# A change to a kernel

A Trainium2 kernel in Tile. Each change is traced through the code before it is run; then its result is given, and at the end why.

## The inputs

From the reference program:

~~~python
D_MODEL = 1024
BATCH = 1
SEQ = 256
DEPTH = 1
CHUNK = 64
Q_BLOCK = 128
EPS = 1e-6
MLA_HEADS = 8
MLA_NOPE = 64
MLA_ROPE = 32
MLA_QK = MLA_NOPE + MLA_ROPE
MLA_V = 64
MLA_Q_LORA = 384
MLA_KV_LORA = 256
ROPE_THETA = 10000.0
DIFF_HEADS = 4
DIFF_HEAD_DIM = 64
DIFF_V = 2 * DIFF_HEAD_DIM
REL_BUCKETS = 32
REL_MAX_DIST = 128
MIX_WIDTH = MLA_HEADS * MLA_V + DIFF_HEADS * DIFF_V
IN_WIDTHS = (MLA_Q_LORA, MLA_KV_LORA, MLA_ROPE,
             DIFF_HEADS * 2 * DIFF_HEAD_DIM, DIFF_HEADS * 2 * DIFF_HEAD_DIM, DIFF_HEADS * DIFF_V)
IN_WIDTH = sum(IN_WIDTHS)
IN_SPLITS = np.cumsum(IN_WIDTHS)[:-1].tolist()
N_GROUPS = 4
EXPERTS_PER_GROUP = 4
N_EXPERTS = N_GROUPS * EXPERTS_PER_GROUP
TOP_K = 2
D_EXPERT = 512
DEPTH_2 = 2
N_META = 16
CHUNK_2 = 128
PAD = CHUNK_2 - N_META
CONV_A_WIDTH = D_MODEL
CONV_A_K = 3
SSD_HEAD_DIM = 64
SSD_HEADS = D_MODEL // SSD_HEAD_DIM
SSD_INNER = SSD_HEADS * SSD_HEAD_DIM
SSD_GROUPS = 4
SSD_STATE = 128
SSD_CONV_K = 4
RET_HEADS = 4
def setup_inputs(seed=0):
    out = dict(first_inputs(seed))
    for name, value in second_inputs(seed + 1).items():
        if name != "x":
            out[name + "_2"] = value
    return out
def setup_inputs(seed=0):
    import zlib
    import numpy as np
    out = dict(_drawn_inputs(seed))
    spreads = {}
    factors = {'mla_cq_g': 8.0,
     'mla_ckv_g': 3.457,
     'mla_q_g': 7.144,
     'mla_k_g': 6.988,
     'diff_q_g': 4.896,
     'diff_k_g': 6.652,
     'b_rg': 22.204,
     'b_re': 45.457,
     'ssd_conv_b_2': 2.92,
     'ssd_norm_2': 31.898,
     'norm_ffn_post_2': 3.184,
     'diff_subln_g': 3.257,
     'norm_mix_post_2': 2.767}
    for name, (base, spread) in spreads.items():
        noise = np.random.default_rng([zlib.crc32(name.encode()), seed]).standard_normal(out[name].shape)
        drawn = base * np.exp(spread * noise) if base else spread * noise
        out[name] = __import__('jax').numpy.asarray(drawn.astype(out[name].dtype))
    for name, factor in factors.items():
        out[name] = (out[name] * factor).astype(out[name].dtype)
    return out
~~~

## The kernel

This version passes the check below. Parts that the changes do not touch are left out, as marked.

~~~python
import math
from contextlib import ExitStack
import numpy as np
import concourse.bass as bass
import concourse.bacc as bacc
import concourse.tile as tile
from concourse import mybir
from concourse._compat import with_exitstack
from concourse.bass_utils import run_bass_kernel_spmd as _run
F32 = mybir.dt.float32
F32R = mybir.dt.float32r
BF16 = mybir.dt.bfloat16
I32 = mybir.dt.int32
AF = mybir.ActivationFunctionType
ALU = mybir.AluOpType
AX = mybir.AxisListType
P = 128
D = 1024
KD = D // P
SEQ = 256
META = 16
T2 = SEQ + META
# ... lines 23 to 27 left out
def _chunks(w, per):
    k, f = w.shape
    kt, mt = k // P, f // P
    a = w.reshape(kt, P, mt // per, per, P).transpose(2, 1, 3, 0, 4)
    return np.ascontiguousarray(a).reshape(mt // per, P, per * kt * P)
def _cols(v):
# ... lines 34 to 39 stand in the diff
CC = {}
def _pack_cols(parts, index):
    at = 0
    out = []
    for name, a in parts:
        assert a.shape[0] == P and a.ndim == 2, name
        index[name] = (at, a.shape[1])
        at += a.shape[1]
        out.append(a)
    return np.ascontiguousarray(np.concatenate(out, axis=1))
def _rows(a, n=P):
    r = np.zeros((n, a.shape[1]), a.dtype)
    r[: a.shape[0]] = a
    return r
def _consts():
    p = np.arange(P)
    f32 = np.float32
    ident = np.eye(P, dtype=f32)
    tri = (p[:, None] <= p[None, :]).astype(f32)
    uinc = -(p[:, None] >= p[None, :]).astype(f32)
    later = (p[:, None] > p[None, :]).astype(f32)
# ... lines 61 to 66 stand in the diff
    m_sb = np.concatenate([strict, zero, strict], axis=1)
    t = np.arange(T2)
    m_sb0 = np.where((t[None, :] <= (p % 32)[:, None]) | ((p % 32)[:, None] >= META), NEG, 0.0).astype(f32)
    m_ssd = np.concatenate([causal, causal], axis=1)
    half = np.where((p[:, None] < 64) & (p[None, :] >= 64), NEG, 0.0).astype(f32)
    m_att = np.concatenate([half, zero, half], axis=1)
    inv = (np.float32(10000.0) ** (-np.arange(16, dtype=f32) / f32(16))).astype(f32)
    z64, h64 = np.zeros(64, f32), np.full(64, math.pi / 2, f32)
    i4 = np.concatenate([inv] * 4)
    k_inv = np.concatenate([i4, i4])
    k_ph = np.concatenate([h64, z64])
# ... lines 78 to 87 stand in the diff
    step = np.zeros((32, P), f32)
    for ki in range(4):
        for j in range(31):
# ... lines 91 to 93 left out
    thrc = np.tile(np.array(thr, f32), 4)[:, None]
    kblk = (p[:, None] // 32 == np.arange(4)[None, :]).astype(f32)
    first4 = np.broadcast_to(np.array([4.0, 3.0, 2.0, 1.0], f32)[None, :], (P, 4))
# ... lines 97 to 103 stand in the diff
    ang = (pos[None, :] * finv[:, None]).astype(f32)
    cosr, sinr = np.cos(ang).astype(f32), np.sin(ang).astype(f32)
    dec, dec0 = [], np.zeros((P, T2), f32)
    for h in range(4):
        lg = np.log(1.0 - 2.0 ** (-5.0 - h))
        c = np.arange(256)
        full = np.where(c[None, :] >= p[:, None], np.exp(lg * np.maximum(c[None, :] - p[:, None], 0)), 0.0) / 16.0
        dec.append(full.astype(f32))
        r = np.arange(META)
        dec0[32 * h:32 * h + META] = np.where(t[None, :] >= r[:, None], np.exp(lg * np.maximum(t[None, :] - r[:, None], 0)), 0.0) / 16.0
    m16 = _rows(np.where(np.arange(16)[None, :] < np.arange(16)[:, None], NEG, 0.0).astype(f32))
    sel = _rows((np.arange(16)[:, None] == np.arange(1024)[None, :] // 64).astype(f32))
    c2 = [("sel", sel), ("tri", tri), ("uinc", uinc), ("later", later), ("u32", u32), ("m16", m16), ("cos", cosr), ("sin", sinr), ("dec", np.concatenate(dec, axis=1)), ("dec0", dec0)]
    return c1, c2, cm
def pack(i):
# ... lines 119 to 124 stand in the diff
    posk = np.repeat(pos.reshape(64, 4).T, 32, axis=0)
    o["pos"] = np.ascontiguousarray(np.concatenate([posq, posk], axis=1))
    c1, c2, cm = _consts()
    kg = f["mla_k_g"][0]
    lam = np.zeros((P, 4), np.float32)
    for n, nm in enumerate(("lambda_q1", "lambda_k1", "lambda_q2", "lambda_k2")):
# ... lines 131 to 141 stand in the diff
        ("bias20", np.broadcast_to(bias20[None, :], (P, 20))),
        ("wr", np.concatenate([f["w_rg"][0], f["w_re"][0]], axis=1).reshape(KD, P, 20).transpose(1, 0, 2).reshape(P, KD * 20)),
    ]
    o["c1"] = _pack_cols(parts, C1)
# ... lines 146 to 148 left out
    per = []
    for l in range(2):
        q = []
        for n, nm in (("nmp", "norm_mix_pre_2"), ("nmo", "norm_mix_post_2"), ("nfp", "norm_ffn_pre_2"),
                      ("nfo", "norm_ffn_post_2"), ("ssdn", "ssd_norm_2"), ("cb", "ssd_conv_b_2")):
            q.append((n, _cols(f[nm][l])))
        for t in range(3):
            q.append((f"ca{t}", _cols(f["conv_a_2"][l, t])))
        for t in range(4):
            q.append((f"cw{t}", _cols(f["ssd_conv_w_2"][l, t])))
        q.append(("dsk", np.ascontiguousarray(np.repeat(f["ssd_d_2"][l], 64).reshape(8, P).T)))
        q.append(("dtb", _rows(f["ssd_dt_bias_2"][l][:, None])))
        q.append(("alog", _rows(f["ssd_a_log_2"][l][:, None])))
        o7 = 3 * D + D + 2048
        q.append(("wdt", f["w_in_2"][l][:, o7:o7 + 16].reshape(KD, P, 16).transpose(1, 0, 2).reshape(P, KD * 16)))
        per.append(_pack_cols(q, C2))
    o["cl"] = np.ascontiguousarray(np.stack(per))
    o["w_ada"] = _chunks(f["w_ada"][0], 2)
    wi = f["w_in"][0]
    cq, ckv = wi[:, :384], wi[:, 384:640]
    kpe, dq, dk, dv = wi[:, 640:672], wi[:, 672:1184], wi[:, 1184:1696], wi[:, 1696:2208]
# ... lines 170 to 176 stand in the diff
    o["w_o"] = _chunks(f["w_o"][0], 2)
    gu = np.stack([f["w_gate"][0], f["w_up"][0]], axis=1).reshape(NEXP, 2, 2, 4, P, 512)
    dn = f["w_down"][0].reshape(NEXP, 1, 4, P, 2, 512).transpose(0, 1, 4, 2, 3, 5)
    gud = [gu.reshape(NEXP, 4, 4, P, 512), dn.reshape(NEXP, 2, 4, P, 512)]
    o["w_moe"] = np.ascontiguousarray(np.concatenate(gud, axis=1).transpose(0, 1, 3, 2, 4)).reshape(NEXP, 6, P, 2048)
    for l in range(2):
        w = f["w_in_2"][l]
        at = np.cumsum([0, D, D, D, D, 2 * D, 16, D, D, D, D, D, D, D, 4 * D])
        ab, ac, ax, z, xbc, _, rq, rk, rv, rg, sq, sk, sv, gt = [w[:, at[j]:at[j + 1]] for j in range(14)]
        o[f"sb{l}"] = _chunks(np.concatenate([sv, mix(sq, sk)], axis=1), 2)
        def heads(*ws):
            return np.concatenate([a.reshape(D, 4, -1) for a in ws], axis=2).reshape(D, -1)
        o[f"ret{l}"] = _chunks(np.concatenate([rv, heads(rq, rk, rg)], axis=1), 2)
        o[f"ssd{l}"] = _chunks(heads(xbc[:, D:D + 512], xbc[:, D + 512:], xbc[:, :D], z), 2)
        o[f"cv{l}"] = _chunks(mix(ac, ax, ab), 2)
        o[f"gu{l}"] = np.concatenate([
            _chunks(mix(gt[:, n * D:(n + 1) * D], f["w_branch_2"][l, n]), 2) for n in (1, 3, 0, 2)], axis=0)
# ... lines 194 to 196 left out
        fo = f["w_ffn_out_2"][l].reshape(KFF, P, 4, 2, P).transpose(2, 1, 3, 0, 4)
        for n, (a, b) in enumerate(((0, 8), (8, 16), (16, 22))):
            o[f"fo{l}_{n}"] = np.ascontiguousarray(fo[:, :, :, a:b]).reshape(4, P, 2 * (b - a) * P)
    return o
@with_exitstack
def kernel_body(ctx, tc, a, out, dbg=None):
    nc = tc.nc
    PS = bass.MemoryType.PSUM
# ... lines 205 to 211 stand in the diff
    def mm(o, l, r, start, stop):
        nc.tensor.matmul(o, l, r, start=start, stop=stop, skip_group_check=True)
    def stt(o, in0, s, in1, op0, op1):
        V.scalar_tensor_tensor(o, in0, s, in1, op0, op1)
# ... lines 216 to 223 stand in the diff
        return raw
    def split(s, n_el, pool=None):
        wh = (pool or sp).tile([P, 1024], F32R, name="wh", tag="wh")
        wl = (pool or sp).tile([P, 1024], F32R, name="wl", tag="wl")
        act(wh[:, :n_el], s, AF.Copy)
        V.tensor_sub(wl[:, :n_el], s, wh[:, :n_el].bitcast(F32))
        return wh, wl
    def wstream(src, kt, per, n):
        unit = max(1, 8 // kt)
        for ci in range(n):
            raw = raw_in(src[ci], per * kt * P)
            for u in range(0, per, unit):
                nu = min(unit, per - u)
                n_el = nu * kt * P
                wh, wl = split(raw[:, u * kt * P:u * kt * P + n_el], n_el)
                for m in range(nu):
                    def wk(w_, m=m):
                        return lambda k: w_[:, (m * kt + k) * P:(m * kt + k + 1) * P]
                    yield wk(wh), wk(wl)
    def acc_fm(ps, wh, wl, kt, xh, xl, k0=0, start=True, stop=True, cols=None):
        c = cols or slice(0, P)
        for k in range(kt):
            mm(ps, wh(k)[:, c], xh[k0 + k], start and k == 0, False)
            mm(ps, wh(k)[:, c], xl[k0 + k], False, False)
        for k in range(kt):
            mm(ps, wl(k)[:, c], xh[k0 + k], False, stop and k == kt - 1)
    def acc_tm(ps, wh, wl, kt, xh, xl):
        first = True
        for j in range(2):
            t = slice(j * P, (j + 1) * P)
            o = ps[:, t]
            for k in range(kt):
                mm(o, xh[k][:, t], wh(k), first, False)
                first = False
                mm(o, xh[k][:, t], wl(k), False, False)
            for k in range(kt):
                mm(o, xl[k][:, t], wh(k), False, k == kt - 1)
# ... lines 261 to 268 stand in the diff
    nc.gpsimd.memset(nones, -1.0)
    eps = const.tile([P, 1], F32, name="eps")
    nc.gpsimd.memset(eps, EPS)
    identb = const.tile([P, P], BF16, name="identb")
    V.tensor_copy(identb, ident)
    def mk_hilo(pool, tag):
        def f(src, w):
            hi = pool.tile([P, T2], F32R, name=tag, tag=tag)[:, :w]
            lo = pool.tile([P, T2], F32R, name=tag, tag=tag)[:, :w]
            act(hi, src, AF.Copy)
            V.tensor_sub(lo, src, hi.bitcast(F32))
            return hi, lo
        return f
    def mk_rstd(scr):
        def f(ps, w, n, parts=P):
# ... lines 284 to 290 left out
        act(e, ps, AF.Exp, scale=-1.0)
        V.tensor_scalar(e, e, 1e18, 1.0, ALU.min, ALU.add)
        act(e, e, AF.Ln)
        act(e, e, AF.Exp, scale=-1.0)
        return e
    mod = mp.tile([P, 48], F32, name="mod")
    cs = mp.tile([P, 8], F32, name="cs")
    cls = []
    for l in range(2):
        cl = mp.tile([P, a["cl"].shape[2]], F32, name=f"cl{l}")
        cls.append(cl)
    gate = mp.tile([P, 2, 16], F32, name="gate")
    sel = mp.tile([P, 2, 16], F32, name="sel")
    cnt = mp.tile([1, 1], I32, name="cnt")
    x1 = []
    moe = ExitStack()
    hm = moe.enter_context(tc.tile_pool(name="hm", bufs=1))
    def hbig(n):
        return hm.tile([P, 1024], F32R, name=f"hb{n}", tag=f"hb{n}")
# ... lines 310 to 315 stand in the diff
    pg = front.enter_context(tc.tile_pool(name="pg", bufs=2, space=PS))
    py = front.enter_context(tc.tile_pool(name="py", bufs=4, space=PS))
    pn = front.enter_context(tc.tile_pool(name="pn", bufs=1, space=PS))
    pb = front.enter_context(tc.tile_pool(name="pb", bufs=1, space=PS))
    def scr(w, parts=P):
        return fs.tile([P, 384], F32, name="s", tag="s")[:parts, :w]
    def fsc(w, parts=P):
        return ff.tile([P, SEQ], F32, name="f", tag="f")[:parts, :w]
    def keep(tag, w=SEQ, dt=F32):
        return fp.tile([P, w], dt, name=tag, tag=tag)
    def psg(w=512):
        return pg.tile([P, 512], F32, name="g", tag="g")[:, :w]
    def psy(w=512):
        return py.tile([P, 512], F32, name="y", tag="y")[:, :w]
    def psn(w=512):
# ... lines 331 to 339 stand in the diff
    def sumsq(srcs, w, sc_, lhs=None):
        ps = psn(w)
        for n, s in enumerate(srcs):
            q = sc_(w)
            act(q, s, AF.Square)
            mm(ps, lhs if lhs is not None else ones, q, n == 0, n == len(srcs) - 1)
# ... lines 346 to 386 stand in the diff
        V.tensor_copy(rows, ps[:8])
        cp = psb(8)
        nc.tensor.transpose(cp, rows, ident[:8, :8])
        s = slice(group * 8, group * 8 + 8)
        V.tensor_tensor(mod[:, s], cp, k1("b_ada")[:, s], ALU.add)
        yield
    def chain(*gs):
        for g in gs:
            yield from g
    def take(g, n):
        for _ in range(n):
# ... lines 398 to 405 stand in the diff
    rs = rstd_f(sumsq(x, SEQ, fsc), SEQ, D)
    hb = [hbig(n) for n in range(4)]
    hh = [hb[k // 4][:, k % 4 * SEQ:(k % 4 + 1) * SEQ] for k in range(KD)]
    hl = [hb[2 + k // 4][:, k % 4 * SEQ:(k % 4 + 1) * SEQ] for k in range(KD)]
    for k in range(KD):
        t, u = fsc(SEQ), fsc(SEQ)
        stt(t, x[k], colA[:, k:k + 1], rs, ALU.mult, ALU.mult)
        act(u, t, AF.Identity, bias=sh1[:, k:k + 1])
        act(hh[k], u, AF.Copy)
# ... lines 415 to 421 stand in the diff
    V.tensor_scalar(kf, kf, -big, None, ALU.add)
    p1 = 6.28125
    p2 = float(np.array(int(np.float32(2 * math.pi - p1).view(np.int32)) & -4096, np.int32).view(np.float32))
    p3 = 2 * math.pi - p1 - p2
    for c in (p1, p2, p3):
        stt(ang, kf, -c, ang, ALU.mult, ALU.add)
    V.tensor_scalar(ang, ang, tr[:, 1:2], None, ALU.add)
    V.tensor_scalar(kf, ang, math.pi, -2 * math.pi, ALU.is_gt, ALU.mult)
    V.tensor_tensor(ang, ang, kf, ALU.add)
    V.tensor_scalar(ang, ang, 3.1415925, -3.1415925, ALU.min, ALU.max)
    sin = act(csk, ang, AF.Sin)
# ... lines 433 to 447 stand in the diff
    def bias_gen():
        for qt, n in ((0, 0), (1, 0), (1, 1)):
# ... lines 450 to 458 stand in the diff
            V.tensor_tensor(bias[:, o], bps, k1("m_att")[:, o].unsqueeze(2).broadcast_to([P, 128, 4]), ALU.add)
# ... lines 460 to 540 stand in the diff
        for m in range(4):
            ps = psg(SEQ)
            acc_tm(ps, *next(st), KD, hh, hl)
            for j in range(2):
                act(dvt[j][:, m * P:(m + 1) * P], ps[:, j * P:(j + 1) * P], AF.Copy)
            yield
        for m in range(4):
            for lst, col, nm in ((dqs, "dqg", "dq"), (dks, "dkg", "dk")):
                ps = psg(SEQ)
                acc_fm(ps, *next(st), KD, hh, hl)
                r = rstd_f(sumsq([ps], SEQ, fsc, k1("blk64")), SEQ, 64)
                t = keep(f"{nm}{m}")
                stt(t, ps, k1(col), r, ALU.mult, ALU.mult)
# ... lines 554 to 583 stand in the diff
        o = ops[64 * (h % 2):64 * (h % 2) + 64]
        mm(o[:, 0:128], mvt[0][:, h * 64:h * 64 + 64], t[:, 0:128], True, True)
        mm(o[:, 128:256], mvt[0][:, h * 64:h * 64 + 64], t[:, 128:256], True, False)
        mm(o[:, 128:256], mvt[1][:, h * 64:h * 64 + 64], t[:, 256:384], False, True)
        if h % 2:
            f = scr(SEQ)
            act(f, ops, AF.Copy)
# ... lines 591 to 609 stand in the diff
            s = psy(384)
            mm(s[:, 0:128], dqs[h][r_, 0:128], dks[h][r_, 0:128], True, True)
            mm(s[:, 128:384], dqs[h][r_, 128:256], dks[h][r_], True, True)
# ... lines 613 to 624 stand in the diff
        mm(o[:, 0:128], dvt[0][:, vs], t[:, 0:128], True, True)
        mm(o[:, 128:256], dvt[0][:, vs], t[:, 128:256], True, False)
        mm(o[:, 128:256], dvt[1][:, vs], t[:, 256:384], False, True)
        r = rstd_s(sumsq([o], SEQ, scr), SEQ, P)
# ... lines 629 to 645 stand in the diff
        mm(nps, ones, q, m == 0, m == KD - 1)
        x1.append(t)
        show(f"x1_{m}", t)
    rs = rstd_s(nps, SEQ, D)
    ht = [[hbig(2 * q + i).rearrange("p (j c) -> p j c", j=2) for i in range(2)] for q in range(2)]
    lg = psb(40).rearrange("p (j c) -> p j c", j=2)
    hts = []
    for k in range(KD):
        t, u = scr(SEQ), scr(SEQ)
        stt(t, x1[k], colA[:, 8 + k:9 + k], rs, ALU.mult, ALU.mult)
        act(u, t, AF.Identity, bias=sh2[:, k:k + 1])
        for j in range(2):
            mm(lg[:, j], u[:, j * P:(j + 1) * P], k1("wr")[:, k * 20:(k + 1) * 20], k == 0 and j == 0, k == KD - 1)
# ... lines 659 to 662 left out
        if k % 4 == 3:
            for j in range(2):
                hi, lo = ht[0][k // 4][:, j], ht[1][k // 4][:, j]
# ... lines 666 to 693 left out
    oh1, e2, oh2, gi, both = [w[:, :, 44 + 4 * n:48 + 4 * n] for n in range(5)]
# ... lines 695 to 724 left out
    def experts(s0, pre):
# ... lines 726 to 729 left out
        wr_ = mo.enter_context(tc.tile_pool(name=q + "w", bufs=1 if s0 else 5))
# ... lines 731 to 779 left out
        def gemm(ps, e, c0, nch, lhs, side=None):
            n = nch * 4
            for c in range(nch):
                raw = chunk(e, c0 + c)
                for u in range(2):
                    wh, wl = split(raw[:, u * 1024:(u + 1) * 1024], 1024, wr_)
# ... lines 786 to 793 left out
        def gate_up(e, st, side=None):
# ... lines 795 to 842 left out
        else:
# ... lines 844 to 849 left out
            for e in range(NEXP + 1):
                here, prev, more = e < NEXP, e > 0, e + 1 < NEXP
                th = het(e - 1, sts[e - 1]) if prev else none
# ... lines 853 to 865 left out
                if here:
                    sts[e]["side"] = w
                    next(gu)
# ... lines 869 to 874 left out
    with tc.If(over > P):
        yo, mo = experts(P, None)
        for k in range(KD):
            stt(x1[k], yo[k // 2][:, k % 2], g2[:, k:k + 1], x1[k], ALU.mult, ALU.add)
# ... lines 879 to 887 stand in the diff
    mo.close()
    moe.close()
    gn = ctx.enter_context(tc.tile_pool(name="gn", bufs=16))
    ga = ctx.enter_context(tc.tile_pool(name="ga", bufs=24))
    gy = ctx.enter_context(tc.tile_pool(name="gy", bufs=32))
    bs = ctx.enter_context(tc.tile_pool(name="bs", bufs=8))
    bf = ctx.enter_context(tc.tile_pool(name="bf", bufs=6))
    vp = ctx.enter_context(tc.tile_pool(name="vp", bufs=2))
    xp = ctx.enter_context(tc.tile_pool(name="xp", bufs=2))
    c2p = ctx.enter_context(tc.tile_pool(name="c2p", bufs=1))
    pg2 = ctx.enter_context(tc.tile_pool(name="pg2", bufs=3, space=PS))
    py2 = ctx.enter_context(tc.tile_pool(name="py2", bufs=4, space=PS))
# ... lines 900 to 902 left out
    def scr(w, parts=P):
        return bs.tile([P, 384], F32, name="s", tag="s")[:parts, :w]
    def fsc(w, parts=P):
        return bf.tile([P, T2], F32, name="f", tag="f")[:parts, :w]
    def psg(w=512):
        return pg2.tile([P, 512], F32, name="g", tag="g")[:, :w]
    def psy(w=512):
        return py2.tile([P, 512], F32, name="y", tag="y")[:, :w]
    def psn(w=512):
        return pn2.tile([P, 512], F32, name="n", tag="n")[:, :w]
# ... lines 913 to 916 left out
    rstd_f = mk_rstd(fsc)
    def sumsq(srcs, w, sc_):
        ps = psn(w)
        for n, s in enumerate(srcs):
            q = sc_(w)
            act(q, s, AF.Square)
            mm(ps, ones, q, n == 0, n == len(srcs) - 1)
        return ps
# ... lines 925 to 937 left out
    def layer(l, hs):
        first = l == 0
        q0 = 0 if first else META
        TQ = T2 - q0
        tq = slice(q0, T2)
        o1 = META - q0
        cl = cls[l]
# ... lines 945 to 949 left out
        for k in range(KD):
            t = scr(T2)
            stt(t, hs[k], kc("nmp", k), rs, ALU.mult, ALU.mult)
            hi, lo = hilo_n(t, T2)
# ... lines 954 to 957 left out
        def proj(st, w=T2, q=False):
            ps = psg(w)
            acc_fm(ps, *next(st), KD, xhq if q else xh, xlq if q else xl)
            return ps
        def softplus(z, w, parts=P):
            u = scr(w, parts)
            act(u, z, AF.Abs)
            act(u, u, AF.Exp, scale=-1.0)
            act(u, u, AF.Ln, bias=1.0)
            o = scr(w, parts)
            stt(o, z, 0.0, u, ALU.max, ALU.add)
            return o
# ... lines 970 to 975 stand in the diff
            for m in range(KD):
                pgt = proj(gst, TQ, True)
                sg = sigm(fsc, pgt, TQ)
# ... lines 979 to 985 stand in the diff
                    V.tensor_tensor(sg, sg, pu, ALU.mult)
                    V.tensor_tensor(merged[m], merged[m], sg, ALU.add)
                    if last:
                        merged[m] = hilo_y(merged[m], TQ)
        wdh = mp.tile([P, KD * 16], F32R, name="wdh", tag="wdh")
        wdl = mp.tile([P, KD * 16], F32R, name="wdl", tag="wdl")
        act(wdh, kc("wdt"), AF.Copy)
        V.tensor_sub(wdl, kc("wdt"), wdh.bitcast(F32))
        ps = psg(T2)
        acc_fm(ps[:16], lambda k: wdh[:, k * 16:(k + 1) * 16], lambda k: wdl[:, k * 16:(k + 1) * 16], KD, xh, xl, cols=slice(0, 16))
        dtr = scr(T2, 16)
        act(dtr, ps[:16], AF.Identity, bias=kc("dtb")[:16])
# ... lines 998 to 1004 left out
        ps = psy(64).rearrange("p (v s h) -> p v s h", v=2, s=2)
# ... lines 1006 to 1010 left out
        ps = psy(32)
# ... lines 1012 to 1017 left out
        ps = psy(48)
# ... lines 1019 to 1024 left out
        ps = psy(48)
# ... lines 1026 to 1032 left out
        ps = psy(256)
# ... lines 1034 to 1046 left out
        st = wstream(a[f"ssd{l}"], KD, 2, 12)
# ... lines 1048 to 1058 left out
        for g in range(4):
# ... lines 1060 to 1095 left out
            for j in range(2):
                pr = g * 2 + j
# ... lines 1098 to 1159 left out
        st = wstream(a[f"sb{l}"], KD, 2, 12)
# ... lines 1161 to 1218 left out
        st = wstream(a[f"ret{l}"], KD, 2, 16)
        rv = [vp.tile([P, 1024], F32, name="v", tag="v") for _ in range(2)]
# ... lines 1221 to 1282 left out
        st = wstream(a[f"cv{l}"], KD, 2, 12)
        ys[0] = []
        for m in range(KD):
            pc = proj(st)
            cc = fsc(T2)
# ... lines 1288 to 1290 left out
            V.tensor_tensor(u, cc, px, ALU.mult)
            cv = fsc(T2)
            V.tensor_scalar(cv, u, kc("ca2", m), None, ALU.mult)
            for s in range(1, 3):
                stt(cv[:, s:], u[:, :T2 - s], kc(f"ca{2 - s}", m), cv[:, s:], ALU.mult, ALU.add)
            pb_ = proj(st, TQ, True)
            t = fsc(TQ)
            V.tensor_tensor(t, cv[:, tq], pb_, ALU.mult)
            show(f"ya{l}_{m}", t)
            ys[0].append(hilo_y(t, TQ))
        gated(0)
        gated(2)
# ... lines 1303 to 1310 stand in the diff
                mm(ps, ones, q, n == 0, n == KD - 1)
                ts.append(t)
            rs = rstd_s(ps, TQ, D)
            for n in range(KD):
                u = scr(TQ)
                stt(u, ts[n], kc(gain, n), rs, ALU.mult, ALU.mult)
                V.tensor_tensor(ts[n], hq[n], u, ALU.add)
            return ts
        st = wstream(a[f"wo{l}"], KD, 2, 4)
# ... lines 1320 to 1330 left out
        for k in range(KD):
            t = scr(TQ)
            stt(t, hs2[k], kc("nfp", k), rs, ALU.mult, ALU.mult)
            hi, lo = hilo_n(t, TQ)
            fh.append(hi)
            fl.append(lo)
        st = wstream(a[f"fi{l}"], KD, 2, KFF)
        ah, al = [], []
        for m in range(KFF):
# ... lines 1340 to 1346 left out
            hi, lo = (hilo_y if m < 16 else hilo_a)(sg, TQ)
# ... lines 1348 to 1359 left out
    hs = layer(0, hs)
    for k in range(KD):
        show(f"l0_{k}", hs[k])
    hs = layer(1, hs)
# ... lines 1364 to 1382 left out
~~~

## The check

Each version is built for the chip and then run in the instruction-level simulator with its race detector on. The run must end, and the outputs must be finite and agree with the reference within bounds. A version can fail by a data race, a semaphore race, a deadlock, NaN or inf, wrong values, a read of memory that it has not written, or a refusal by the build. The simulator fills memory that was never written with NaN and refuses most reads of bytes that still belong to an earlier tile. Tile gives a tile its slot at its first write; tiles of one tag take their slots in the order in which the code first writes them, while other ready work may be reordered; a deadlock over slots is found when the kernel is built.

## Change 1, to the kernel above

~~~diff
--- before.py
+++ after.py
@@ -34,6 +34,7 @@
     return np.ascontiguousarray(v.reshape(-1, P).T)
 ROPE4 = np.concatenate([np.arange(16), 16 + np.arange(16), 16 + np.arange(16), np.arange(16)])
 QROWS = np.concatenate([np.arange(64), 64 + ROPE4])
+QROWS2 = np.concatenate([64 + ROPE4, np.arange(64)])
 KPE = np.concatenate([np.arange(32), np.arange(32), ROPE4[32:], ROPE4[32:]])
 C1 = {}
 C2 = {}
@@ -61,6 +62,7 @@
     blk64 = (p[:, None] // 64 == p[None, :] // 64).astype(f32)
     u32 = np.where((p[:, None] // 32 == p[None, :] // 32) & (p[:, None] >= p[None, :]), -1.0, 0.0).astype(f32)
     o96 = np.broadcast_to((p[:, None] < 96), (P, P)).astype(f32)
+    o96b = np.broadcast_to(((p[:, None] + 64) % P < 96), (P, P)).astype(f32)
     strict = np.where(p[None, :] <= p[:, None], NEG, 0.0).astype(f32)
     causal = np.where(p[None, :] < p[:, None], NEG, 0.0).astype(f32)
     zero = np.zeros((P, P), f32)
@@ -78,10 +80,7 @@
     s32 = np.concatenate([-np.ones(16, f32), np.ones(16, f32)])
     k_sg = np.concatenate([np.ones(64, f32), s32, s32])
     trig = np.stack([k_inv, k_ph, k_sg], axis=1)
-    ysum = np.zeros((P, P), f32)
-    for r in range(64):
-        ysum[r, 64 + r] = 1.0
-        ysum[64 + r, 64 + r] = 1.0
+    ysum = (p[:, None] % 64 == p[None, :] % 64).astype(f32)
     lo = [0, 1, 2, 3, 4, 5, 6, 7, 8, 12, 16, 23, 32, 46, 64, 91]
     thr = [-1e9] + [float(-(lo[16 - j] - 1)) for j in range(1, 16)] + [float(lo[j - 15]) for j in range(16, 31)] + [1e9]
     val = [15 - j for j in range(16)] + [j + 1 for j in range(16, 31)]
@@ -97,7 +96,7 @@
     stri = (p[:, None] < p[None, :]).astype(f32)
     iota = np.ascontiguousarray(np.broadcast_to(np.arange(256, dtype=f32)[None, :], (P, 256)))
     cm = [("ident", ident), ("iota", iota), ("m_sb", m_sb), ("m_sb0", m_sb0), ("m_ssd", m_ssd)]
-    c1 = [("blk64", blk64), ("o96", o96), ("ysum", ysum), ("stri", stri), ("m_att", m_att), ("trig", trig),
+    c1 = [("blk64", blk64), ("o96", o96), ("o96b", o96b), ("ysum", ysum), ("stri", stri), ("m_att", m_att), ("trig", trig),
           ("step", _rows(step)), ("thr", thrc), ("kblk", kblk), ("first4", first4)]
     pos = (112 + np.arange(T2)).astype(f32)
     finv = (np.float32(10000.0) ** (-np.arange(128, dtype=f32) / f32(128))).astype(f32)
@@ -119,6 +118,7 @@
     f = {n: np.asarray(a) for n, a in i.items()}
     o = {}
     o["xT"] = np.ascontiguousarray(f["x"][0].T.reshape(KD, P, SEQ).transpose(1, 0, 2))
+    o["cv"] = _cols(f["c"][0])
     o["metaT"] = np.ascontiguousarray(f["meta_2"].T.reshape(KD, P, META).transpose(1, 0, 2))
     pos = f["positions"][0].astype(np.int32) if f["positions"].dtype != np.int32 else f["positions"][0]
     posq = np.broadcast_to(pos[None, :], (P, SEQ))
@@ -131,11 +131,11 @@
         lam[:64, n] = f[nm][0]
     bias20 = np.concatenate([f["b_rg"][0], f["b_re"][0]])
     parts = c1 + [
-        ("c", _cols(f["c"][0])), ("b_ada", _cols(f["b_ada"][0])),
+        ("b_ada", _cols(f["b_ada"][0])),
         ("norm1", _cols(f["norm1_g"][0])), ("norm2", _cols(f["norm2_g"][0])),
         ("cq", _cols(f["mla_cq_g"][0])), ("ckv", _cols(f["mla_ckv_g"][0])),
-        ("qg", f["mla_q_g"][0][QROWS][:, None]),
-        ("kg", _rows(kg[:64, None])), ("kpg", kg[64:][KPE][:, None]),
+        ("qg", np.stack([f["mla_q_g"][0][QROWS], f["mla_q_g"][0][QROWS2]], axis=1)),
+        ("kg", np.tile(kg[:64], 2)[:, None]), ("kpg", kg[64:][KPE][:, None]),
         ("dqg", np.tile(f["diff_q_g"][0], 2)[:, None]), ("dkg", np.tile(f["diff_k_g"][0], 2)[:, None]),
         ("subln", f["diff_subln_g"][0][:, None]), ("lam", lam),
         ("relb", _rows(f["rel_bias"])),
@@ -170,7 +170,8 @@
     def mix(*ws):
         return np.stack([a.reshape(D, -1, P) for a in ws], axis=2).reshape(D, -1)
     o["w_in"] = _chunks(np.concatenate([cq, ckv, kpe[:, KPE], dv, mix(dq, dk)], axis=1), 2)
-    wq = f["w_uq"][0].reshape(384, 8, 96)[:, :, QROWS].reshape(384, 1024)
+    wq = f["w_uq"][0].reshape(384, 4, 2, 96)
+    wq = np.stack([wq[:, :, 0, QROWS], wq[:, :, 1, QROWS2]], axis=2).reshape(384, 1024)
     o["w_uq"] = _chunks(wq, 4)
     wkv = f["w_ukv"][0].reshape(256, 8, 128)
     o["w_ukv"] = _chunks(np.concatenate([wkv[:, :, :64].reshape(256, 512), wkv[:, :, 64:].reshape(256, 512)], axis=1), 8)
@@ -205,7 +206,7 @@
     const = ctx.enter_context(tc.tile_pool(name="const", bufs=1))
     wp = ctx.enter_context(tc.tile_pool(name="wp", bufs=3))
     sp = ctx.enter_context(tc.tile_pool(name="sp", bufs=3))
-    hp = ctx.enter_context(tc.tile_pool(name="hp", bufs=8))
+    hp = ctx.enter_context(tc.tile_pool(name="hp", bufs=1))
     mp = ctx.enter_context(tc.tile_pool(name="mp", bufs=1))
     act = nc.scalar.activation
     V = nc.vector
@@ -216,8 +217,8 @@
     def show(name, ap):
         if dbg is not None and name in dbg:
             nc.sync.dma_start(dbg[name], ap)
-    def hold(tag, w=T2):
-        return hp.tile([P, T2], F32, name=tag, tag=tag)[:, :w]
+    def hold(tag):
+        return hp.tile([P, KD, T2], F32, name=tag, tag=tag)
     def raw_in(src, w=2048):
         raw = wp.tile([P, 2048], F32, name="raw", tag="raw")
         nc.sync.dma_start(raw[:, :w], src)
@@ -261,8 +262,6 @@
     nc.scalar.preload_act_table_set("natural_log_exp_and_others")
     ident = const.tile([P, P], F32, name="ident")
     nc.sync.dma_start(ident, a["ident"])
-    iota = const.tile([P, SEQ], F32, name="iota")
-    nc.scalar.dma_start(iota, a["iota"])
     ones = const.tile([P, P], F32, name="ones")
     nc.gpsimd.memset(ones, 1.0)
     nones = const.tile([P, P], F32, name="nones")
@@ -310,6 +309,7 @@
     front = ExitStack()
     fp = front.enter_context(tc.tile_pool(name="fp", bufs=1))
     fs = front.enter_context(tc.tile_pool(name="fs", bufs=8))
+    f2 = front.enter_context(tc.tile_pool(name="f2", bufs=4))
     ff = front.enter_context(tc.tile_pool(name="ff", bufs=6))
     fb = front.enter_context(tc.tile_pool(name="fb", bufs=4))
     fa = front.enter_context(tc.tile_pool(name="fa", bufs=2))
@@ -331,9 +331,9 @@
         return pn.tile([P, 512], F32, name="n", tag="n")[:, :w]
     def psb(w=512):
         return pb.tile([P, 512], F32, name="b", tag="b")[:, :w]
-    def khilo(tag, src, w=SEQ, tags=None):
-        th, tl = tags or (tag + "h", tag + "l")
-        hi, lo = keep(th, w, F32R), keep(tl, w, F32R)
+    def khilo(tag, src, w=SEQ, big=None):
+        t = keep(big or tag, 2 * w, F32R)
+        hi, lo = t[:, :w], t[:, w:]
         act(hi, src, AF.Copy)
         V.tensor_sub(lo, src, hi.bitcast(F32))
         return hi, lo
@@ -346,41 +346,36 @@
         return ps
     rstd_f = mk_rstd(fsc)
     rstd_s = mk_rstd(scr)
-    c1 = fp.tile([P, a["c1"].shape[1]], F32, name="c1")
-    nc.scalar.dma_start(c1, a["c1"])
-    def k1(n):
-        s, w = C1[n]
-        return c1[:, s:s + w]
-    posi = fp.tile([P, 320], I32, name="posi")
-    nc.scalar.dma_start(posi, a["pos"])
-    x = []
-    for k in range(KD):
-        t = hold("h", SEQ)
-        nc.scalar.dma_start(t, a["xT"][:, k])
-        x.append(t)
-    for l in range(2):
-        nc.scalar.dma_start(cls[l], a["cl"][l])
-    m_att = fp.tile([P, 384], BF16, name="m_att")
-    nc.gpsimd.tensor_copy(m_att, k1("m_att"))
-    posf = fp.tile([P, 320], F32, name="posf")
-    nc.gpsimd.tensor_copy(posf, posi)
-    ct = mp.tile([P, 8], F32, name="ct")
-    act(ct, k1("c"), AF.Exp, scale=-1.0)
+    ct, cv = mp.tile([P, 8], F32, name="ct"), mp.tile([P, 8], F32, name="cv")
+    nc.scalar.dma_start(cv, a["cv"])
+    act(ct, cv, AF.Exp, scale=-1.0)
     V.tensor_scalar(ct, ct, 1e18, 1.0, ALU.min, ALU.add)
     V.reciprocal(ct, ct)
-    V.tensor_tensor(cs, k1("c"), ct, ALU.mult)
+    V.tensor_tensor(cs, cv, ct, ALU.mult)
+    onez = fp.tile([P, 15], F32, name="onez")
+    nc.gpsimd.memset(onez, 0.0)
+    nc.gpsimd.memset(onez[:, 7:8], 1.0)
     csz = fp.tile([P, KD, 15], F32, name="csz")
     nc.gpsimd.memset(csz, 0.0)
     V.tensor_copy(csz[:, :, 7], cs)
-    def ada(group):
+    def ada(group, split_=False):
         ps = psb(P)
         for ci in range(4):
             raw = raw_in(a["w_ada"][group * 4 + ci])
             rv = raw.rearrange("p (m k c) -> p m k c", m=2, k=KD)
-            for m in range(2):
-                c = ci * 2 + m
-                for k in range(KD):
-                    mm(ps[:8], csz[:, k, 7 - c:15 - c], rv[:, m, k], c == 0 and k == 0, c == 7 and k == KD - 1)
+            if split_ and ci % 2:
+                accu = fa.tile([P, 2, P], F32, name="accu", tag="accu")
+                V.tensor_scalar(accu, rv[:, :, 0], cs[:, 0:1], None, ALU.mult)
+                for k in range(1, KD):
+                    stt(accu, rv[:, :, k], cs[:, k:k + 1], accu, ALU.mult, ALU.add)
+                for m in range(2):
+                    c = ci * 2 + m
+                    mm(ps[:8], onez[:, 7 - c:15 - c], accu[:, m], False, c == 7)
+            else:
+                for m in range(2):
+                    c = ci * 2 + m
+                    for k in range(KD):
+                        mm(ps[:8], csz[:, k, 7 - c:15 - c], rv[:, m, k], c == 0 and k == 0, c == 7 and k == KD - 1)
             if ci < 3:
                 yield
         rows = fp.tile([8, P], F32, name="rows", tag="rows")
@@ -398,8 +393,27 @@
             next(g, None)
     def mcol(group):
         return mod[:, group * 8:group * 8 + 8]
-    adas = chain(*[ada(n) for n in range(6)])
-    take(adas, 8)
+    c1 = fp.tile([P, a["c1"].shape[1]], F32, name="c1")
+    def k1(n):
+        s, w = C1[n]
+        return c1[:, s:s + w]
+    adas = chain(*[ada(n, n < 2) for n in range(6)])
+    take(adas, 1)
+    xall = hold("h")
+    nc.scalar.dma_start(xall[:, :, META:], a["xT"])
+    x = [xall[:, k, META:] for k in range(KD)]
+    nc.scalar.dma_start(c1, a["c1"])
+    take(adas, 7)
+    posi = fp.tile([P, 320], I32, name="posi")
+    nc.scalar.dma_start(posi, a["pos"])
+    iota = const.tile([P, SEQ], F32, name="iota")
+    nc.scalar.dma_start(iota, a["iota"])
+    for l in range(2):
+        nc.scalar.dma_start(cls[l], a["cl"][l])
+    m_att = fp.tile([P, 384], BF16, name="m_att")
+    nc.gpsimd.tensor_copy(m_att, k1("m_att"))
+    posf = fp.tile([P, 320], F32, name="posf")
+    nc.gpsimd.tensor_copy(posf, posi)
     sh1, sc1, g1, sh2, sc2, g2 = [mcol(n) for n in range(6)]
     colA = mp.tile([P, 16], F32, name="colA")
     stt(colA[:, :8], sc1, 1.0, k1("norm1"), ALU.add, ALU.mult)
@@ -415,7 +429,7 @@
         V.tensor_sub(hl[k], u, hh[k].bitcast(F32))
     tr = k1("trig")
     ang, kf = keep("ang"), keep("kf")
-    csk, csq = keep("csk"), keep("csq")
+    csk, csq = keep("csk"), keep("csq", 2 * SEQ)
     V.tensor_scalar(ang, posf[:, :SEQ], tr[:, 0:1], None, ALU.mult)
     big = 12582912.0
     V.tensor_scalar(kf, ang, 1.0 / (2 * math.pi), big, ALU.mult, ALU.add)
@@ -433,15 +447,26 @@
     with tc.issue_after(sin.ins):
         nc.scalar.preload_act_table_set("natural_log_exp_and_others")
     V.tensor_scalar(csk, csk, tr[:, 2:3], None, ALU.mult)
-    nc.gpsimd.memset(csq[0:64], 1.0)
-    act(csq[64:96], csk[0:32], AF.Copy)
-    act(csq[96:128], csk[64:96], AF.Copy)
+    nc.gpsimd.memset(csq[0:64, :SEQ], 1.0)
+    nc.gpsimd.memset(csq[64:128, SEQ:], 1.0)
+    for r0, cc in ((64, slice(0, SEQ)), (0, slice(SEQ, 2 * SEQ))):
+        act(csq[r0:r0 + 32, cc], csk[0:32], AF.Copy)
+        act(csq[r0 + 32:r0 + 64, cc], csk[64:96], AF.Copy)
     dps = psb(4)
     mm(dps, k1("step")[:32], k1("relb")[:32], True, True)
     delta = mp.tile([P, 4], F32, name="delta")
     V.tensor_copy(delta, dps)
     dblk = mp.tile([P, 4, 4], F32, name="dblk")
     V.tensor_tensor(dblk, k1("kblk").unsqueeze(2).broadcast_to([P, 4, 4]), delta.unsqueeze(1).broadcast_to([P, 4, 4]), ALU.mult)
+    dpart, dres = [], dblk.rearrange("p k h -> p (k h)")
+    for n in range(3):
+        d = mp.tile([P, 16], BF16, name=f"dp{n}")
+        V.tensor_copy(d, dres)
+        if n < 2:
+            r = mp.tile([P, 16], F32, name=f"dr{n}")
+            V.tensor_tensor(r, dres, d, ALU.subtract)
+            dres = r
+        dpart.append(d)
     thr = fp.tile([P, 64], F32, name="thr")
     V.tensor_scalar(thr, posf[:, SEQ:], k1("thr"), None, ALU.subtract)
     bias = fp.tile([P, 384, 4], F32, name="bias")
@@ -450,9 +475,11 @@
             bps = psb().rearrange("p (k h) -> p k h", h=4)
             for g in range(32):
                 gk = n * 32 + g
-                sm = fb.tile([P, P], F32, name="sm", tag="sm")
+                sm = fb.tile([P, P], BF16, name="sm", tag="sm", bufs=8)
                 V.tensor_scalar(sm, posf[:, qt * P:(qt + 1) * P], thr[:, gk:gk + 1], None, ALU.is_le)
-                mm(bps[:, g * 4:g * 4 + 4].rearrange("p k h -> p (k h)"), sm, dblk.rearrange("p k h -> p (k h)"), True, True)
+                bo = bps[:, g * 4:g * 4 + 4].rearrange("p k h -> p (k h)")
+                for n_, d in enumerate(dpart):
+                    mm(bo, sm, d, n_ == 0 and g == 0, n_ == 2)
                 if g % 4 == 3 and g < 31:
                     yield
             o = slice((qt + n) * 128, (qt + n) * 128 + 128)
@@ -460,81 +487,6 @@
             yield
     biases = bias_gen()
     st = wstream(a["w_in"], KD, 2, 9)
-    cqs, ckvs = [], []
-    for m in range(5):
-        ps = psg(SEQ)
-        acc_fm(ps, *next(st), KD, hh, hl)
-        t = keep(f"cqkv{m}")
-        act(t, ps, AF.Copy)
-        take(biases, 2)
-        (cqs if m < 3 else ckvs).append(t)
-    def normed(tag, ts, n, cols):
-        r = rstd_f(sumsq(ts, SEQ, fsc), SEQ, n)
-        hs, ls = [], []
-        for k, t in enumerate(ts):
-            u = fsc(SEQ)
-            stt(u, t, cols[:, k:k + 1], r, ALU.mult, ALU.mult)
-            hi, lo = khilo(f"{tag}{k}", u)
-            hs.append(hi)
-            ls.append(lo)
-        return hs, ls
-    cqh, cql = normed("cq", cqs, 384, k1("cq"))
-    ckh, ckl = normed("ckv", ckvs, 256, k1("ckv"))
-    ps = psg(SEQ)
-    acc_fm(ps, *next(st), KD, hh, hl)
-    sqt = fsc(SEQ)
-    act(sqt[:32], ps[:32], AF.Square)
-    kps = psn(SEQ)
-    mm(kps, ones[:32], sqt[:32], True, True)
-    kss = keep("kss")
-    act(kss, kps, AF.Copy)
-    kp = fsc(SEQ)
-    stt(kp, ps, k1("kpg"), csk, ALU.mult, ALU.mult)
-    yps = psn(SEQ)
-    mm(yps, k1("ysum"), kp, True, True)
-    ysb = keep("ysb")
-    act(ysb, yps, AF.Copy)
-    st2 = wstream(a["w_ukv"], 2, 8, 1)
-    ks = []
-    for m in range(4):
-        wh, wl = next(st2)
-        for i in range(2):
-            ps = psg(SEQ)
-            acc_fm(ps[:64], wh, wl, 2, ckh, ckl, cols=slice(64 * i, 64 * i + 64))
-            q = fsc(SEQ)
-            act(q[:64], ps[:64], AF.Square)
-            sps = psn(SEQ)
-            mm(sps, ones[:64], q[:64], True, True)
-            r = fsc(SEQ)
-            V.tensor_tensor(r, sps, kss, ALU.add)
-            act(r, r, AF.Ln, scale=1.0 / 96, bias=eps)
-            act(r, r, AF.Exp, scale=-0.5)
-            t = keep(f"k{2 * m + i}")
-            stt(t[:64], ps[:64], k1("kg")[:64], r[:64], ALU.mult, ALU.mult)
-            V.tensor_tensor(t[64:], ysb[64:], r[64:], ALU.mult)
-            ks.append(t)
-            take(biases, 2)
-    mvt = [keep(f"mv{j}", 512) for j in range(2)]
-    for m in range(4):
-        ps = psg(SEQ)
-        acc_tm(ps, *next(st2), 2, ckh, ckl)
-        for j in range(2):
-            act(mvt[j][:, m * P:(m + 1) * P], ps[:, j * P:(j + 1) * P], AF.Copy)
-    def softmax_rows(s, o, scale):
-        for lo_, hi_ in ((0, 128), (128, 384)):
-            mx = fb.tile([P, 4], F32, name="mx", tag="mx")
-            V.tensor_reduce(mx[:, 0:1], s[:, lo_:hi_], AX.X, ALU.max)
-            V.tensor_scalar(mx[:, 1:2], mx[:, 0:1], -scale, None, ALU.mult)
-            act(o[:, lo_:hi_], s[:, lo_:hi_], AF.Exp, scale=scale, bias=mx[:, 1:2], accum_out=mx[:, 2:3])
-            V.reciprocal(mx[:, 3:4], mx[:, 2:3])
-            yield lo_, hi_, mx[:, 3:4]
-    def pT_of(pm):
-        ps = psy(384)
-        for n in range(3):
-            nc.tensor.transpose(ps[:, n * P:(n + 1) * P], pm[:, n * P:(n + 1) * P], ident)
-        t = scr(384)
-        act(t, ps, AF.Copy)
-        return t
     dvt = [keep(f"dv{j}", 512) for j in range(2)]
     dqs, dks = [], []
     def diff_proj():
@@ -554,30 +506,133 @@
                 lst.append(t)
                 yield
     dproj = diff_proj()
+    cqs, ckvs = [], []
+    for m in range(5):
+        ps = psg(SEQ)
+        acc_fm(ps, *next(st), KD, hh, hl)
+        t = keep(f"cqkv{m}")
+        act(t, ps, AF.Copy)
+        take(biases, 2)
+        (cqs if m < 3 else ckvs).append(t)
+    def normed(tag, ts, n, cols):
+        r = rstd_f(sumsq(ts, SEQ, fsc), SEQ, n)
+        hs, ls = [], []
+        for k, t in enumerate(ts):
+            u = fsc(SEQ)
+            stt(u, t, cols[:, k:k + 1], r, ALU.mult, ALU.mult)
+            hi, lo = khilo(f"{tag}{k}", u)
+            hs.append(hi)
+            ls.append(lo)
+        return hs, ls
+    ckh, ckl = normed("ckv", ckvs, 256, k1("ckv"))
+    ps = psg(SEQ)
+    acc_fm(ps, *next(st), KD, hh, hl)
+    sqt = fsc(SEQ)
+    act(sqt[:32], ps[:32], AF.Square)
+    kps = psn(SEQ)
+    mm(kps, ones[:32], sqt[:32], True, True)
+    kss = keep("kss")
+    act(kss, kps, AF.Copy)
+    kp = fsc(SEQ)
+    stt(kp, ps, k1("kpg"), csk, ALU.mult, ALU.mult)
+    take(dproj, 1)
+    yps = psn(SEQ)
+    mm(yps, k1("ysum"), kp, True, True)
+    ysb = keep("ysb")
+    act(ysb, yps, AF.Copy)
+    cqh, cql = normed("cq", cqs, 384, k1("cq"))
+    def fs2():
+        return f2.tile([P, 2, SEQ], F32, name="f2", tag="f2")
+    st2 = wstream(a["w_ukv"], 2, 8, 1)
+    ks = []
+    for m in range(4):
+        ps = psg(SEQ)
+        acc_fm(ps, *next(st2), 2, ckh, ckl)
+        q = fsc(SEQ)
+        act(q, ps, AF.Square)
+        take(dproj, 1)
+        sps = psn().rearrange("p (i t) -> p i t", i=2)
+        for i in range(2):
+            mm(sps[:, i], ones[64 * i:64 * i + 64], q[64 * i:64 * i + 64], i == 0, True)
+        r = fs2()
+        V.tensor_tensor(r, sps, kss.unsqueeze(1).broadcast_to([P, 2, SEQ]), ALU.add)
+        act(r, r, AF.Ln, scale=1.0 / 96, bias=eps)
+        act(r, r, AF.Exp, scale=-0.5)
+        for i in range(2):
+            nr, pr = slice(64 * i, 64 * i + 64), slice(64 - 64 * i, 128 - 64 * i)
+            t = keep(f"k{2 * m + i}")
+            stt(t[nr], ps[nr], k1("kg")[nr], r[nr, i], ALU.mult, ALU.mult)
+            V.tensor_tensor(t[pr], ysb[pr], r[pr, i], ALU.mult)
+            ks.append(t)
+        take(biases, 2)
+    mvt = [keep(f"mv{j}", 512) for j in range(2)]
+    for m in range(4):
+        ps = psg(SEQ)
+        acc_tm(ps, *next(st2), 2, ckh, ckl)
+        for j in range(2):
+            act(mvt[j][:, m * P:(m + 1) * P], ps[:, j * P:(j + 1) * P], AF.Copy)
+        take(biases, 2)
+    def softmax_rows(s, o, scale):
+        mx = fb.tile([P, 8], F32, name="mx", tag="mx")
+        cut = (slice(0, 128), slice(128, 384))
+        for n, c in enumerate(cut):
+            V.tensor_reduce(mx[:, n:n + 1], s[:, c], AX.X, ALU.max)
+        V.tensor_scalar(mx[:, 2:4], mx[:, 0:2], -scale, None, ALU.mult)
+        for n, c in enumerate(cut):
+            act(o[:, c], s[:, c], AF.Exp, scale=scale, bias=mx[:, 2 + n:3 + n], accum_out=mx[:, 4 + n:5 + n])
+        V.reciprocal(mx[:, 6:8], mx[:, 4:6])
+        return [(c, mx[:, 6 + n:7 + n]) for n, c in enumerate(cut)]
+    def pT_of(pm):
+        ps = psy(384)
+        for n in range(3):
+            nc.tensor.transpose(ps[:, n * P:(n + 1) * P], pm[:, n * P:(n + 1) * P], ident)
+        t = scr(384)
+        act(t, ps, AF.Copy)
+        return t
     cat_h, cat_l = [], []
     st2 = wstream(a["w_uq"], 3, 4, 2)
     qs = []
-    def mla_q(h):
-        ps = psg(SEQ)
-        acc_fm(ps, *next(st2), 3, cqh, cql)
-        r = rstd_f(sumsq([ps], SEQ, fsc, k1("o96")), SEQ, 96)
-        t = keep(f"q{h}")
-        stt(t, ps, k1("qg"), r, ALU.mult, ALU.mult)
+    def mla_q():
+        ps = psg().rearrange("p (i t) -> p i t", i=2)
+        for i in range(2):
+            acc_fm(ps[:, i], *next(st2), 3, cqh, cql, start=i == 0)
+        q = fs2()
+        act(q, ps, AF.Square)
+        sps = psn().rearrange("p (i t) -> p i t", i=2)
+        for i in range(2):
+            mm(sps[:, i], k1("o96b" if i else "o96"), q[:, i], i == 0, True)
+        r = fs2()
+        act(r, sps, AF.Ln, scale=1.0 / 96, bias=eps)
+        act(r, r, AF.Exp, scale=-0.5)
+        t = keep(f"qp{len(qs) // 2}", 2 * SEQ)
+        tv = t.rearrange("p (i t) -> p i t", i=2)
+        for i in range(2):
+            stt(tv[:, i], ps[:, i], k1("qg")[:, i:i + 1], r[:, i], ALU.mult, ALU.mult)
         V.tensor_tensor(t, t, csq, ALU.mult)
-        qs.append(t)
-    ops = None
-    mla_q(0)
-    mla_q(1)
-    for h in range(8):
-        if h + 2 < 8:
-            mla_q(h + 2)
+        qs.extend([tv[:, 0], tv[:, 1]])
+    def mla_a(h):
         s = psy(384)
         mm(s, identb, m_att, True, False)
         mm(s[:, 0:128], qs[h][:, 0:128], ks[h][:, 0:128], False, False)
         mm(s[:, 128:384], qs[h][:, 128:256], ks[h], False, True)
         pm = scr(384)
-        for lo_, hi_, rd in softmax_rows(s, pm, 96 ** -0.5):
-            V.tensor_scalar(pm[:, lo_:hi_], pm[:, lo_:hi_], rd, None, ALU.mult)
+        return pm, softmax_rows(s, pm, 96 ** -0.5)
+    ops = None
+    mla_q()
+    nxt = mla_a(0)
+    for h in range(8):
+        if h % 2 == 0 and h < 6:
+            mla_q()
+        pm, rds = nxt
+        if h + 1 < 8:
+            nxt = mla_a(h + 1)
+        if h % 2:
+            take(dproj, 1)
+        else:
+            take(adas, 1)
+        take(dproj if h < 3 else adas, 1 if h < 7 else 0)
+        for c, rd in rds:
+            V.tensor_scalar(pm[:, c], pm[:, c], rd, None, ALU.mult)
         t = pT_of(pm)
         if h % 2 == 0:
             ops = psy(SEQ)
@@ -591,19 +646,18 @@
             hi, lo = khilo(f"om{h // 2}", f)
             cat_h.append(hi)
             cat_l.append(lo)
-        if h < 6:
-            take(dproj, 2)
-        take(adas, 1)
+    take(dproj, 12)
+    take(biases, 24)
     lq = mp.tile([64, 2], F32, name="lq")
     lm = k1("lam")[:64].rearrange("p (m n) -> p m n", n=2)
     V.tensor_tensor(lq, lm[:, :, 0], lm[:, :, 1], ALU.mult)
-    lps = psb(2)
+    lps = psn(2)
     mm(lps, ones[:64], lq, True, True)
     le = mp.tile([P, 2], F32, name="le")
     act(le, lps, AF.Exp)
     nlam = mp.tile([P, 1], F32, name="nlam")
     stt(nlam, le[:, 1:2], -(0.8 - 0.6), le[:, 0:1], ALU.add, ALU.subtract)
-    for h in range(4):
+    def diff_a(h):
         pms = []
         for m in range(2):
             r_ = slice(64 * m, 64 * m + 64)
@@ -613,12 +667,18 @@
             u = scr(384)
             stt(u, s, 0.125, bias[:, :, h], ALU.mult, ALU.add)
             pm = scr(384)
-            pms.append((pm, list(softmax_rows(u, pm, 1.0))))
-        (p0, r0), (p1_, r1) = pms
+            pms.append((pm, softmax_rows(u, pm, 1.0)))
+        return pms
+    nxt = diff_a(0)
+    for h in range(4):
+        (p0, r0), (p1_, r1) = nxt
+        if h + 1 < 4:
+            nxt = diff_a(h + 1)
+        take(adas, 1)
         for n in range(2):
-            lo_, hi_, rd = r1[n]
-            V.tensor_scalar(p1_[:, lo_:hi_], p1_[:, lo_:hi_], rd, nlam, ALU.mult, ALU.mult)
-            stt(p0[:, lo_:hi_], p0[:, lo_:hi_], r0[n][2], p1_[:, lo_:hi_], ALU.mult, ALU.add)
+            c, rd = r1[n]
+            V.tensor_scalar(p1_[:, c], p1_[:, c], rd, nlam, ALU.mult, ALU.mult)
+            stt(p0[:, c], p0[:, c], r0[n][1], p1_[:, c], ALU.mult, ALU.add)
         t = pT_of(p0)
         o = psy(SEQ)
         vs = slice(h * P, h * P + P)
@@ -629,17 +689,17 @@
         f = scr(SEQ)
         stt(f, o, k1("subln"), r, ALU.mult, ALU.mult)
         act(f, f, AF.Copy, scale=0.8)
-        hi, lo = khilo(f"od{h}", f, tags=(f"q{2 * h}", f"q{2 * h + 1}"))
+        hi, lo = khilo(f"od{h}", f, big=f"qp{h}")
         cat_h.append(hi)
         cat_l.append(lo)
-        take(adas, 1)
     stt(colA[:, 8:], sc2, 1.0, k1("norm2"), ALU.add, ALU.mult)
     st = wstream(a["w_o"], KD, 2, 4)
     nps = psn(SEQ)
+    xm = hold("m")
     for m in range(KD):
         ps = psg(SEQ)
         acc_fm(ps, *next(st), KD, cat_h, cat_l)
-        t = hold("m", SEQ)
+        t = xm[:, m, :SEQ]
         stt(t, ps, g1[:, m:m + 1], x[m], ALU.mult, ALU.add)
         q = scr(SEQ)
         act(q, t, AF.Square)
@@ -879,9 +939,10 @@
         mo.close()
     yb, mo = experts(0, pre)
     hs = []
+    hx_ = hold("h")
+    nc.scalar.dma_start(hx_[:, :, :META], a["metaT"])
     for k in range(KD):
-        t = hold("h")
-        nc.scalar.dma_start(t[:, :META], a["metaT"][:, k])
+        t = hx_[:, k]
         stt(t[:, META:], yb[k // 2][:, k % 2], g2[:, k:k + 1], x1[k], ALU.mult, ALU.add)
         hs.append(t)
         show(f"b1_{k}", t)
@@ -970,6 +1031,7 @@
         ys = {}
         gst = wstream(a[f"gu{l}"], KD, 2, 32)
         merged = []
+        mg_ = hold("m")
         def gated(n):
             last = n == 2
             yh, yl = [t[0] for t in ys[n]], [t[1] for t in ys[n]]
@@ -979,7 +1041,7 @@
                 pu = psg(TQ)
                 acc_fm(pu, *next(gst), KD, yh, yl)
                 if n == 1:
-                    t = hold("m", TQ)
+                    t = mg_[:, m, :TQ]
                     V.tensor_tensor(t, sg, pu, ALU.mult)
                     merged.append(t)
                 else:
@@ -1303,8 +1365,9 @@
         def post(srcs, gain, hq, tag):
             ps = psn(TQ)
             ts = []
+            tb = hold(tag)
             for n, s in enumerate(srcs):
-                t = hold(tag, TQ)
+                t = tb[:, n, :TQ]
                 act(t, s, AF.Copy)
                 q = scr(TQ)
                 act(q, s, AF.Square)
~~~

### Trace

1. Hunks in order.
- Host: `QROWS2`, `o96b`, a full `ysum`, input `cv`, two-column `qg`, tiled `kg`; odd heads of `wq` put rope rows first.
- `hp` bufs 8 to 1; `hold` returns `[P, KD, T2]`; tags h, m, `post` tags.
- `iota` load moved later; new pool `f2` (4 slots); `khilo` uses one tile of `2 * w`.
- `ada` gains `split_` (`accu` in `fa`, `onez`; bank `pb`); loads of `c1`, `xall`, `posi` reordered.
- `csq` doubled; `dpart` in BF16; `sm` BF16; three matmuls per `g` in `pb`.
- `diff_proj` moved up; K heads in pairs (`pg`, `pn`, `f2`); `softmax_rows` returns a list; `mla_q` in pairs (tag `qp`); both attention loops pipelined; `take` calls moved; `lps` moved to `psn`.
- `xm`, `hx_`, `mg_`, `tb` as single held tiles.

2. `c1` order. `take(adas, 1)` runs `ada(0)` only to the yield after ci=0. `k1("b_ada")` is read on the fourth step, inside `take(adas, 7)`, after `dma_start(c1, ...)`. The loading of `a["cv"]` by the launcher is left out. `onez[:, 7 - c:15 - c]` is all ones in column c, so it sums `accu` over partitions into row c; ci=1 gives c=2,3, ci=3 gives c=6,7, and only c=0,k=0 starts. The split is sound.

3. Count of `adas` steps. Each group takes 4 steps, 24 in all; 8 are taken early (groups 0, 1). MLA loop:
- h=0, h=2: one `adas`, one `dproj`.
- h=1: two `dproj`.
- h=3, h=5: one `dproj`, one `adas`.
- h=4, h=6: two `adas`.
- h=7: one `dproj`, then a take of 0.
That is 1+1+1+2+1+2 = 8, total 16 (groups 2, 3). The diff loop adds 4, total 20, so group 4 (`sc2`) is written at h=3, before `stt(colA[:, 8:], sc2, ...)`. The old code took 8+8+4 = 20 too, which agrees. Group 5 (`g2`) is drained in lines left out.

4. Single slot `pb`. `biases` has 3 x 8 = 24 steps. Takes: 5 x 2 = 10, K loop 4 x 2 = 8, `mvt` loop 4 x 2 = 8; total 26. The generator is finished before `ada(2)` first writes its `psb(P)` at h=0, so no open `bps` blocks it. `lps` now sits in `psn`, and at that point group 3 is complete anyway. Within `ada`, `cp = psb(8)` follows `tensor_copy(rows, ps[:8])`, the last read of `ps`. No cycle there.

5. Bias accumulation. Only `n_ == 0 and g == 0` starts. The Trainium skill (PSUM — Partial Sum Buffer) states that a first matmul clears the written bits over the whole bank, and later ones overwrite where the bit is clear. Columns 16g to 16g+16 are thus overwritten by n_=0 and summed by n_=1,2. `sm` holds 0 or 1, exact in BF16, and three BF16 parts carry about 24 bits of `delta`. Both operands are BF16.

6. Stream `st`: 18 units. Five go to `cqkv`, the sixth to `kpe`, and only then comes `take(dproj, 1)`, so dv gets units 7 to 10 as packed. `dproj` has 12 steps: 1 + 4 + 7 (h=0:1, h=1:2, h=2:1, h=3:1, h=5:1, h=7:1) = 12. The `wp` slots: at h=0 the live `raw` tiles are `w_in`, `w_uq` chunk 0 and a short-lived `w_ada` chunk; `w_ukv` was fully split at its last unit. Three fit.

7. `pg` has two slots. In the K loop `ps` is live across `take(dproj, 1)`. For m=0,1,2 that step is dv m=1,2,3, and for m=3 it is `dq0`. Each takes the other slot and its reads (`act`, `sumsq`, `stt`) are traced before `sps`. `dq0` takes `psn` and frees it through `rstd_f` before `sps = psn()`. `q` survives the few `fsc` tiles between, out of 6 slots, provided `mk_rstd` (body left out) takes few. Closed on slot counts.

8. The K-loop matmuls into `sps`:
`mm(sps[:, i], ones[64 * i:64 * i + 64], q[64 * i:64 * i + 64], i == 0, True)`.
- i=0: operands on partitions 0 to 63, output all 128 partitions, columns 0 to 255 of the `pn` bank.
- i=1: operands on partitions 64 to 127, same partitions, columns 256 to 511 of the same bank.
`psn()` is `[P, 512]` F32, 2048 bytes, one bank. The Trainium skill (TensorE: Matmul & The Clock Gate) states that the row tile position follows the operands' start partition and that matmuls in distinct row groups run concurrently. So these are row tiles 0 and 64. Does anything order them? Both read `q`, written once by `act(q, ps, AF.Square)`; they write disjoint bytes; no instruction lies between them. The PSUM page states that different row tiles cannot write one bank at once, that software must synchronise them, and that such a pair raises the collision error. Tile gives two TensorE instructions queue order only, which does not cover row tiles. The old line wrote a fresh `psn(SEQ)` from `ones[:64]` alone. In `diff_a` each row half has its own `psy(384)`. This is a bank conflict at m=0, repeated to m=3.

9. K values. `t[nr]` takes head 2m+i from `ps[nr]` with the tiled `kg`. `ysum` gives output row c the sum of `kp` rows c%64 and c%64+64, so both halves of `ysb` hold the rope rows. Odd heads have rope on 0 to 63, matching `QROWS2`. `o96b` selects p<32 and p>=64, the 96 distinct rows of the odd layout. The right half of `csq` has cos on 0 to 31, sin on 32 to 63 and ones above. Both SBUF inputs of each new vector op start on the same partition. Values agree.

10. `mla_q`. The second half has `start=False` on cleared bits and overwrites. Its `sps` matmuls contract over all 128 partitions, so no row tiles arise. `qs` gains pair 1 at h=0, before `mla_a(2)` at h=1, and pair 3 at h=4.

11. `psy` and `scr` slots. At odd h: `ops`, next `s`, the transpose tile; three of 4. Diff loop: `p0`, `p1_`, two next `pm`, one `u`, `t`; within 8. `mx`: two current and two next fill 4 slots exactly. Tag `qp{h}` is `[P, 512]` in both uses and is rewritten after the MLA loop.

12. `hold` with one slot. `xall` is last read in the `w_o` loop, before `hx_`. `xm` is read when `hx_` is filled, before `mg_` is written. The `post` tags and their callers are left out; a `tb` sharing a tag with a tile still read later in `post` cannot be judged from the printed lines. Space per tag is unchanged at 8704 bytes; `f2` adds 8 KiB and no total can be formed.

13. Weighing. Steps 2 to 7 and 9 to 11 close. A slot deadlock or lack of space at build would come first, but neither follows from printed lines. The fault that does follow is step 8: two row tiles writing one `pn` bank with queue order only, on every schedule that issues them back to back. The forecast is a PSUM bank conflict at the first K pair.

Verdict before the run: it fails with a data race (chance of passing: 30 in 100).

### Result

The version failed with a data race.

~~~text
PsumBankConflict: PSUM bank conflict (core 0): PE WRITE(n_990) and the earlier PE WRITE(n_990) both use PSUM bank 6, partitions 0-31, and nothing orders them: the earlier instruction is PE instruction #581 and engine PE is only synchronized with PE instructions through #535. PSUM collision: two Tensor Engine matmuls from different row tiles (stationary operands at SBUF partitions 0 and 64, tiling mode 64x128) write the same PSUM bank quadrant (partitions 0-127 and 0-127) without ordering. The PE array runs different row tiles of one tiling mode concurrently; on trn2 this is NRT error 1004 (PSUM_COLLISION) at 4 or more fp32 columns per matmul and silently wrong sums at 1-2 columns.
Prior Instruction I-991 :  PE Matmult wait:S[Activation_49]>=67 out=[dt.float32@n_990_set:[[512, 128], [1, 256]]] in=[dt.float32@f_933_set:[[256, 64], [1, 256]], dt.float32@ones_73_set:[[128, 64], [1, 128]]] start_tensor_calc=True stop_tensor_calc=True tile_size=(64, 128) tile_position=(0, 0) 
Current Instruction I-992 :  PE Matmult out=[dt.float32@n_990_set+256:[[512, 128], [1, 256]]] in=[dt.float32@f_933_set+16384:[[256, 64], [1, 256]], dt.float32@ones_73_set+8192:[[128, 64], [1, 128]]] start_tensor_calc=False stop_tensor_calc=True tile_size=(64, 128) tile_position=(64, 0)  update:S[PE_49]+=2
~~~

## Trying a fix

Step 8 of the trace found this fault. `n_990` is the shared `sps` tile: I-991 is i=0, tile position (0, 0), and I-992 is i=1, tile position (64, 0), at offset 256 of bank 6. PE is synchronized only through #535, before #581.

~~~diff
--- before.py
+++ after.py
@@ -552,9 +552,9 @@
         act(q, ps, AF.Square)
         take(dproj, 1)
-        sps = psn().rearrange("p (i t) -> p i t", i=2)
+        r = fs2()
         for i in range(2):
-            mm(sps[:, i], ones[64 * i:64 * i + 64], q[64 * i:64 * i + 64], i == 0, True)
-        r = fs2()
-        V.tensor_tensor(r, sps, kss.unsqueeze(1).broadcast_to([P, 2, SEQ]), ALU.add)
+            sps = psy(SEQ)
+            mm(sps, ones[64 * i:64 * i + 64], q[64 * i:64 * i + 64], True, True)
+            V.tensor_tensor(r[:, i], sps, kss, ALU.add)
         act(r, r, AF.Ln, scale=1.0 / 96, bias=eps)
         act(r, r, AF.Exp, scale=-0.5)
~~~

Each row tile now writes its own `py` bank, and reuse of a slot waits for the `tensor_tensor` read. The four `psy` slots have no other user in the K loop, so no open tile blocks them, and no space is added. Each sum starts its own bank, so the values stay. The first version reached the simulator, so its slots and space passed the build. The risk left is a later fault, in the attention loops or `post`, behind the stop. Chance of passing: 83 in 100.

The patched version passed the check.

The run confirms that with each `sps` in its own `py` tile the simulator finds no conflict, and that the attention loops and `post` hide no fault that it reports; the patched version was not run on a chip. The patch cures the fault. It gives up the shared two-half `sps` tile and its single add, now two adds of 256 columns. Squares, `fs2`, `Ln` and `Exp` stay paired. The printed code shows no other place to mend.

## Why change 1 failed

The message and the pages cited in step 8 give the rule: different row tiles of one tiling mode run concurrently, so two of them writing one bank quadrant must be ordered, and disjoint columns do not help. Before the change, the K loop issued one matmul per `sps = psn(SEQ)` tile, always from `ones[:64]`, so only one row tile wrote that tile.

A chip would be harmed too: at 256 columns per matmul the message gives error 1004 (not run on a chip).

The trace in hindsight. Step 8 decided it, and its pair, bank layout and rule hold.

The failure came in the simulator, so the build found no slot deadlock and no lack of space; that settles the build doubts of steps 12 and 13 for the failing version. The patched version differs only in the tiles that the two matmuls write, in the start flag of the second, in the place of `r = fs2()` and in the split add, and it passed, which bears out the outcome of steps 2 to 7 and 9 to 11 in the simulator. The trace named no second fault.

Four steps rested on left-out lines: step 2 (loading `a["cv"]`), step 3 (draining group 5), step 7 (the body of `mk_rstd`) and step 12 (the `post` tags).

To carry over. When a change packs several matmul outputs into one PSUM tile, check the start partition of each matmul's operands: slices such as `[0:64]` and `[64:128]` are different row tiles, and in one tiling mode they must not write one bank quadrant unordered. Giving each row tile its own PSUM tile keeps them in different banks while both tiles are live, and reuse of a slot waits for the earlier tile. A full 128-partition stationary operand with zeros on the unwanted rows gives the same sum from a single row tile, if the moving operand also covers all 128 partitions and holds finite values there.
